# A change to a kernel

A Trainium2 kernel in raw Bass. Each change is traced through the code before it is run; then its result is given, and at the end why.

## The inputs

From the reference program:

~~~python
D_MODEL = 1024
BATCH = 1
SEQ = 512
DEPTH = 1
N_MEM = 256
D_MIX = D_MODEL
D_A = D_MIX // 4
D_B = D_MIX // 4
D_C = D_MIX // 2
H_A = 4
H_B = 4
H_C = 4
DH_A = D_A // H_A
DH_B = D_B // H_B
DH_C = D_C // H_C
CHUNK = 128
CONV_B = 31
CONV_C = 4
CONV_F = 3
N_XHEADS = 4
DH_X = D_MODEL // N_XHEADS
D_FF = ((8 * D_MODEL // 3 + 255) // 256) * 256
D_IN = 2 * D_A + 2 * D_B + 2 * D_C + 2 * H_C
RMS_EPS = 1e-6
LN_EPS = 1e-5
DEPTH_2 = 2
NSA_HEADS = 8
NSA_KV_GROUPS = 2
NSA_HPG = NSA_HEADS // NSA_KV_GROUPS
NSA_HEAD_DIM = 64
NSA_WIDTH = NSA_HEADS * NSA_HEAD_DIM
NSA_KV_WIDTH = NSA_KV_GROUPS * NSA_HEAD_DIM
NSA_N_KV = 6
CMP_BLOCK = 32
CMP_STRIDE = 16
SEL_BLOCK = 64
SEL_TOP_N = 16
WINDOW = 512
NSA_QBLOCK = 64
POOL_WINDOWS = (2, 4, 8, 16)
POOL_GROUPS = len(POOL_WINDOWS)
POOL_WIDTH = D_MODEL - NSA_WIDTH
POOL_GROUP_DIM = POOL_WIDTH // POOL_GROUPS
A_IN = NSA_WIDTH + NSA_N_KV * NSA_KV_WIDTH + 3 * NSA_HEADS + POOL_WIDTH
GLA_HEADS = 4
GLA_KEY_WIDTH = D_MODEL // 2
def setup_inputs(seed=0):
    out = dict(first_inputs(seed))
    for name, value in second_inputs(seed + 1).items():
        if name != "x":
            out[name + "_2"] = value
    return out
def setup_inputs(seed=0):
    import zlib
    import numpy as np
    out = dict(_drawn_inputs(seed))
    spreads = {}
    factors = {'b_igate': 64.0,
     'ln_a_g': 8.0,
     'ln_a_b': 8.0,
     'conv_b_b': 4.263,
     'gn_b_g': 8.0,
     'gn_b_b': 8.0,
     'conv_c_b': 3.972,
     'hn_c_g': 7.498,
     'skip_c': 8.0,
     'norm_x_g': 8.0,
     'norm_mem_g': 8.0,
     'norm_ffn_g': 4.052,
     'conv_f_b': 5.231,
     'a_cmp_pos_2': 7.066,
     'a_cmp_b1_2': 39.956,
     'c_gate_b_2': 5.258}
    for name, (base, spread) in spreads.items():
        noise = np.random.default_rng([zlib.crc32(name.encode()), seed]).standard_normal(out[name].shape)
        drawn = base * np.exp(spread * noise) if base else spread * noise
        out[name] = __import__('jax').numpy.asarray(drawn.astype(out[name].dtype))
    for name, factor in factors.items():
        out[name] = (out[name] * factor).astype(out[name].dtype)
    return out
~~~

## The kernel

This version passes the check below. Parts that the changes do not touch are left out, as marked.

~~~python
from contextlib import ExitStack
import numpy as np
import concourse.bass as bass
from concourse import mybir
F32 = mybir.dt.float32
F32R = mybir.dt.float32r
ACT = mybir.ActivationFunctionType
ALU = mybir.AluOpType
AX = mybir.AxisListType
P = 128
D = 1024
S = 512
MEM = 256
KC = D // P
# ... lines 15 to 17 left out
HID = 4096
GROUPS = HID // P // KC
CONV_B, CONV_C, CONV_F = 31, 4, 3
RING = 4
TILE = KC * P
RMS_EPS, LN_EPS = 1e-6, 1e-5
ALPHA = 4.0 ** 0.25
# ... lines 25 to 28 left out
STAGES = [("mix_in", 17), ("mem_kv", 16), ("mix_out", 8), ("xq", 8), ("xo", 8),
          ("glu0", 24), ("glu1", 24), ("glu2", 20),
          ("nsa_in", 15), ("nsa_out", 8), ("mlp_a", 64), ("gla_in", 25), ("gla_out", 8), ("mlp_b", 64)]
START, END = {}, {}
_at = 0
for _name, _n in STAGES:
    START[_name], END[_name] = _at, _at + _n
    _at += _n
N_TILES = _at
NORMS = ["mix", "mem", "xat", "ffn", "fin", "ln1a", "ln2a", "ln1b", "ln2b"]
LAYER_NORMS = NORMS[5:]
HALF = KC // 2
# ... lines 41 to 66 left out
def weight_stream(i):
# ... lines 68 to 70 left out
    def add(w, cols, k0=0, kc=KC):
# ... lines 72 to 113 left out
    def mlp(layer):
        for g in range(GROUPS):
# ... lines 116 to 201 left out
def memory_map(nc):
# ... lines 203 to 233 left out
    arena = fill(at, [("sq", [2, S]), ("xt", [2, S]), ("rstd", [S]), ("mean", [S])])
# ... lines 235 to 272 left out
class Program:
    def __init__(self, nc, ctx, dram):
        self.nc, self.ctx, self.dram = nc, ctx, dram
        self.m = memory_map(nc)
        self.acc = ctx.enter_context(nc.psum_tensor("acc", [P, RING, 512], F32))[:]
# ... lines 278 to 281 left out
    def sem(self, name):
        if name not in self.sems:
            self.sems[name] = self.ctx.enter_context(self.nc.semaphore(name))
        return self.sems[name]
# ... lines 286 to 293 left out
class Own:
    def __init__(self, engine, sem, base=0):
        self.engine, self.sem, self.base, self.n = engine, sem, base, 0
    def mark(self, instruction):
        instruction.then_inc(self.sem, 1)
        self.n += 1
        return self.n
    def settle(self, n=None):
        self.engine.wait_ge(self.sem, self.base + (self.n if n is None else n))
    def link(self, instruction):
        self.mark(instruction)
        self.settle()
# ... lines 306 to 309 left out
def tensor_program(pr, pe):
    nc, m, acc, misc, sem = pr.nc, pr.m, pr.acc, pr.misc, pr.sem
# ... lines 312 to 314 left out
    def claim(t):
        pe.wait_ge(sem("weights_split"), t + 1)
        if not isinstance(t, int) or t >= RING:
            pe.wait_ge(sem("tile_out"), t - RING + 1)
    def dense(t, slot, hi, lo, kc=KC, n=S, ready=None, first=1):
        claim(t)
        out = acc[:, slot, 0:n]
        for k in range(kc):
            if ready:
                pe.wait_ge(sem(ready), first + k)
# ... lines 325 to 327 left out
        last.then_inc(sem("tile_done"), 1)
    def opening(t0, first_tile, norm):
        slots = [(first_tile + j) % RING for j in range(3)]
        for j in range(3):
            claim(t0 + j)
        for k in range(KC):
            pe.wait_ge(sem("norm_ready"), chunks_before(norm) + k + 1)
            for slot in slots:
                out = acc[:, slot]
# ... lines 337 to 339 left out
                if k == KC - 1:
                    last.then_inc(sem("tile_done"), 1)
    def tokens(t0, width, hi, lo, blocks):
        per = TILE // width
        tiles = KC // per
        pe.wait_ge(sem("tile_out"), t0)
        for j in range(tiles):
            claim(t0 + j)
            w_hi, w_lo = (m[w][:, (t0 + j) % RING].rearrange("p k n -> p (k n)") for w in ("w_hi", "w_lo"))
            for b in range(blocks):
                per_bank = 512 // width
                first, final = b % per_bank == 0, b % per_bank == per_bank - 1
                out = acc[:, (t0 + b // per_bank) % RING, blk(b % per_bank, width)]
                for i in range(per):
                    k = j * per + i
                    mm(out, hi[:, k, blk(b)], w_hi[:, blk(i, width)], start=k == 0 and first, stop=False)
# ... lines 356 to 358 left out
            last.then_inc(sem("tile_done"), 1)
    def stage(name, hi, lo, n, at=0, width=S, norm=None, ready=None):
        if norm:
            opening(START[name], START[name], norm)
        for i in range(3 if norm else 0, n):
            t = START[name] + at + i
# ... lines 365 to 384 left out
    for half in range(2):
        tokens(START["mem_kv"] + 8 + 4 * half, 512, m["mn_hi"], m["mn_lo"], MEM // P)
# ... lines 387 to 462 left out
    stage("mix_out", y_hi, y_lo, KC, ready="y_ready")
    sum_squares("xat")
    stage("xq", x_hi, x_lo, KC, norm="xat")
    def x_scores(head):
        for tb in range(TB):
            i = 4 * head + tb
            if i == 0:
                pe.wait_ge(sem("tile_out"), END["xq"])
# ... lines 471 to 477 left out
    for head in range(4):
# ... lines 479 to 488 left out
        for e in range(2):
# ... lines 490 to 492 left out
            for mb in range(2):
                last = mm(acc[:, c % 4, :], m["mem_v"][:, mb, blk(c)], m["pt_x"][:, mb], start=mb == 0, stop=mb == 1)
            last.then_inc(sem("xa_o"), 1)
    pe.wait_ge(sem("xa_y"), KC)
    stage("xo", y_hi, y_lo, KC)
    sum_squares("ffn")
    def glu_group(g, t0, n):
        opening(t0, START["glu0"], "ffn")
        for j in range(3, 2 * n):
            dense(t0 + j, (START["glu0"] + j) % RING, x_hi, x_lo)
        for c in range(KC):
            j = 2 * n + c
            dense(t0 + j, (START["glu0"] + j) % RING, y_hi, y_lo, kc=n,
                  ready="glu_hidden" if c == 0 else None, first=8 * g + 1)
    with pe.Fori(0, 2) as g:
        glu_group(g, g * 24 + START["glu0"], 8)
    glu_group(2, START["glu2"], 6)
    sum_squares("fin")
    stage("nsa_in", x_hi, x_lo, 5, norm="fin")
    tokens(START["nsa_in"] + 5, 256, x_hi, x_lo, TB)
# ... lines 513 to 532 left out
    pe.wait_ge(sem("tile_out"), START["nsa_in"] + 11)
# ... lines 534 to 549 left out
    pe.wait_ge(sem("tile_out"), END["nsa_in"])
    def n_scores(i, tb):
# ... lines 552 to 555 left out
        mm(acc[:, tb % 2, 0:n], m["q_n"][blk(g, 64), c, blk(tb)], m["k_br"][blk(g, 64), br, 0:n], start=True, stop=False)
        mm(acc[:, tb % 2, tb * P:n], ident, pr.view("causal_neg"), start=False, stop=True)\
# ... lines 558 to 560 left out
    for i in range(16):
# ... lines 562 to 573 left out
        out = acc[blk(g, 64), 2 + c % 2]
# ... lines 575 to 588 left out
    def normed_stage(name, norm):
        for c in range(KC):
            if c == HALF + 1:
                sum_features(norm, 0)
            dense(START[name] + c, (START[name] + c) % RING, y_hi, y_lo)
        sum_features(norm, 1)
        sum_squares(norm)
    def mlp_group(name, g, norm, hidden, next_norm=None):
        t0 = g * 16 + START[name]
        opening(t0, START[name], norm)
        for j in range(3, 16):
            slot = (START[name] + j) % RING
            if j < 8:
                dense(t0 + j, slot, x_hi, x_lo)
            else:
                if next_norm and j == 8 + HALF + 1:
                    sum_features(next_norm, 0)
                dense(t0 + j, slot, y_hi, y_lo, ready=hidden if j == 8 else None, first=g * 8 + 1)
# ... lines 607 to 609 left out
    def mlp(name, norm, hidden, next_norm):
        with pe.Fori(0, GROUPS - 1) as g:
            mlp_group(name, g, norm, hidden)
        mlp_group(name, GROUPS - 1, norm, hidden, next_norm)
    normed_stage("nsa_out", "ln1a")
    mlp("mlp_a", "ln1a", "mlp_a_hidden", "ln2a")
    stage("gla_in", x_hi, x_lo, 9, norm="ln2a")
    gate_w2 = pr.view("gate_w2").rearrange("p (h n) -> p h n", h=4)
    pe.wait_ge(sem("tile_out"), START["gla_in"] + 1)
    for head in range(4):
        mm(misc[:, head, :], gate_w2[0:16, head], m["a_g"][0:16], start=True, stop=True).then_inc(sem("gla_z"), 1)
    for half in range(2):
        tokens(START["gla_in"] + 9 + 4 * half, 512, x_hi, x_lo, TB)
# ... lines 623 to 642 left out
    def gla_out(head):
# ... lines 644 to 647 left out
        for n in range(8):
            for e in range(2):
                at = e * 256 + n // 2 * 64
                out = acc[:, 2 * (head % 2) + n % 2, at:at + 64]
# ... lines 652 to 655 left out
    def gla_sum(head):
        for e in range(2):
            pe.wait_ge(sem("gla_sq"), 2 * head + 2)
            last = mm(acc[:, 2 * ((head + 1) % 2), :], ones, m["sq"][:, e], start=e == 0, stop=e == 1)
        last.then_inc(sem("gla_ss"), 1)
    gla_local(0)
    pe.wait_ge(sem("tile_out"), END["gla_in"])
    for head in range(4):
        gla_out(head)
# ... lines 665 to 668 left out
    normed_stage("gla_out", "ln1b")
    mlp("mlp_b", "ln1b", "mlp_b_hidden", "ln2b")
def scalar_program(pr, act):
    nc, m, acc, misc, sem = pr.nc, pr.m, pr.acc, pr.misc, pr.sem
    f = nc.scalar.activation
    z = m["z"]
    own = Own(act, sem("act_step"))
    def out(t, slot, dst, func=ACT.Copy, src=None, **more):
        act.wait_ge(sem("tile_done"), t + 1)
        f(dst, acc[:, slot] if src is None else src, func, **more).then_inc(sem("tile_out"), 1)
    def out_wide(t, last, dst, func=ACT.Copy, src=None):
        act.wait_ge(sem("tile_done"), last + 1)
        f(dst, acc[:, t % RING] if src is None else src, func).then_inc(sem("tile_out"), 1)
    def rsqrt(dst, src, scale, eps, name):
        own.link(f(dst, src, ACT.Ln, bias=eps, scale=scale))
        f(dst, dst, ACT.Exp, scale=-0.5).then_inc(sem(name), 1)
    def square(name, k, src, n=S):
# ... lines 686 to 716 stand in the diff
        act.wait_ge(sem("norm_added"), chunks_before(name) + KC)
        f(m["sq"][:, 0], misc[:, 0, :], ACT.Square, scale=1.0 / D).then_inc(sem("ln_mean_out"), 1)
        act.wait_ge(sem("ln_var"), i + 1)
        rsqrt(m["rstd"], m["rstd"], 1.0, LN_EPS, "norm_rstd")
        bias, at = name[:3] + "_b", KC * (name[3] == "b")
        for k in range(KC):
            act.wait_ge(sem("ln_scaled"), KC * i + k + 1)
            b = pr.col(bias, at + k)
# ... lines 725 to 737 stand in the diff
        square("mix", k, m["h"])
    rms_rstd("mix")
    act.wait_ge(sem("mem_in"), 16)
    for k in range(KC):
        square("mem", k, m["mem_in"], MEM)
    rms_rstd("mem", MEM)
    act.wait_ge(sem("par_in"), 16)
    act.wait_ge(sem("tile_done"), 1)
    own.mark(f(z[0:4, 0], acc[0:4, 0], ACT.Identity, bias=pr.col("b_igate", 0, 4)))
    out(0, 0, z[0:4, 1], src=acc[32:36, 0])
    for c in range(4):
        out(1 + c, (1 + c) % RING, m["xc"][:, c, CONV_C - 1:])
    for c in range(2):
        out(5 + c, (5 + c) % RING, m["b_in"][:, c, CONV_B - 1:])
    for c in range(2):
        out(7 + c, (7 + c) % RING, z[:, 2 + c], ACT.Sigmoid)
    for c in range(4):
        out(9 + c, (9 + c) % RING, m["oc_gate"][:, c], ACT.Sigmoid)
    for i in range(2):
        out_wide(13 + i, 14, m["v_tok"][:, 2 * i:2 * i + 2], ACT.Gelu,
                 src=acc[:, (13 + i) % RING].rearrange("p (b n) -> p b n", b=2))
# ... lines 759 to 764 left out
    own.link(f(fr, fr, ACT.Identity, bias=pr.col("b_fgate", 0, 4)))
    own.link(f(rt, fr, ACT.Abs))
    own.link(f(rt, rt, ACT.Exp, scale=-1.0))
# ... lines 768 to 771 left out
    f(m["row_em"][0:4], m["row_em"][0:4], ACT.Exp, scale=-1.0).then_inc(sem("row_em"), 1)
    for c in range(8):
        t = START["mem_kv"] + c
        out(t, t % RING, m["mem_k"][:, c], src=acc[:, t % RING, 0:MEM])
    for half in range(2):
        t = START["mem_kv"] + 8 + 4 * half
        out_wide(t, t + 3, m["mem_v"][:, 0, blk(half, 512)])
        f(m["mem_v"][:, 1, blk(half, 512)], acc[:, (t + 1) % RING], ACT.Copy).then_inc(sem("tile_out"), 3)
    act.wait_ge(sem("g_turned"), 1)
    f(m["g_col"], misc[:, 3, 0:16].rearrange("p (b h) -> p b h", b=TB), ACT.Copy).then_inc(sem("g_col"), 1)
# ... lines 782 to 796 left out
    for c in range(2):
        act.wait_ge(sem("std_scaled"), c + 1)
        f(m["conv_b"][:, c], m["conv_b"][:, c], ACT.Silu, scale=pr.col("gn_b_g", c), bias=pr.col("gn_b_b", c))\
            .then_inc(sem("conv_b_act"), 1)
    for head in range(4):
        for x, dst in enumerate((m["q_c"], m["k_c"], m["v_c"])):
            act.wait_ge(sem("qkv"), 3 * head + x + 1)
            src = misc[:, x, :] if x < 2 else misc[:, x, :].rearrange("p (b n) -> p b n", b=TB)
            f(dst, src, ACT.Copy).then_inc(sem("qkv_out"), 1)
        for sb in range(TB):
            act.wait_ge(sem("gap"), 4 * head + sb + 1)
            w = m["w_c"][:, sb, sb * P:]
            f(w, w, ACT.Exp, scale=-1.0).then_inc(sem("w_exp"), 1)
        act.wait_ge(sem("cell_sum"), head + 1)
        f(m["cell"][:, head], misc[:, 2, :], ACT.Copy).then_inc(sem("cell_out"), 1)
    act.wait_ge(sem("den_added"), 4)
    f(m["row_den"][0:4], m["row_den"][0:4], ACT.Abs).then_inc(sem("den_abs"), 1)
    for i in range(2, 6):
        std(i, m["cell"][:, i - 2])
# ... lines 816 to 822 stand in the diff
    def x_exp(head):
        for tb in range(TB):
            act.wait_ge(sem("xa_max"), 4 * head + tb + 1)
            if head >= 2:
                act.wait_ge(sem("xa_turned"), head - 1)
            f(m["p_x"][:, head % 2, tb], misc[:, tb % 2, 0:MEM], ACT.Exp, scale=1.0 / 16, bias=m["xa_neg"][:, tb:tb + 1],
              accum_out=m["xa_sum"][:, tb:tb + 1]).then_inc(sem("xa_exp"), 1)
    x_exp(0)
    for head in range(4):
        if head < 3:
            x_exp(head + 1)
# ... lines 834 to 841 stand in the diff
            act.wait_ge(sem("glu_conv"), g * 8 + (j + 1))
# ... lines 843 to 864 stand in the diff
    act.dma_start(m["small2"], pr.dram["small2"]).then_inc(sem("small2_in"), 16)
    act.dma_start(m["w_cmp"], pr.dram["w_cmp"]).then_inc(sem("w_cmp_in"), 16)
    t0 = START["nsa_in"]
    out(t0, t0 % RING, m["gate_f"][0:24], ACT.Sigmoid, src=acc[0:24, t0 % RING])
    for dst, j in ((m["k_cmp"][:, 0], 1), (m["k_cmp"][:, 1], 2), (m["k_br"][:, 0], 3), (m["k_br"][:, 1], 4)):
        out(t0 + j, (t0 + j) % RING, dst)
    for i in range(2):
        out_wide(t0 + 5 + i, t0 + 6, m["v_br"].rearrange("p r b n -> p b r n")[:, 2 * i:2 * i + 2],
                 src=acc[:, (t0 + 5 + i) % RING].rearrange("p (b r n) -> p b r n", b=2, r=2))
    for c in range(4):
        out(t0 + 7 + c, (t0 + 7 + c) % RING, m["q_n"][:, c])
    for c in range(4):
        out(t0 + 11 + c, (t0 + 11 + c) % RING, m["u_n"][:, c, 16:])
    act.wait_ge(sem("gates_turned"), 1)
    f(m["gate_t"], misc[:, 2, 0:P].rearrange("p (b n) -> p b n", b=TB)[:, :, 0:24], ACT.Copy).then_inc(sem("gate_t"), 1)
# ... lines 880 to 884 left out
    f(m["kc"][:, 0:N_CMP], misc[:, 3, 0:N_CMP], ACT.Copy).then_inc(sem("cmp_kv_out"), 1)
    act.wait_ge(sem("cmp_kv"), 2)
    f(m["vc"][0:N_CMP], misc[0:N_CMP, 2, 256:384], ACT.Copy).then_inc(sem("cmp_kv_out"), 1)
    for g in range(2):
        act.wait_ge(sem("cmp_gap"), g + 1)
        e = m["e_c"][:, g, :, 0:N_CMP]
        f(e, e, ACT.Exp, scale=0.125).then_inc(sem("cmp_exp"), 1)
    for g in range(2):
        for c in range(4):
            act.wait_ge(sem("cmp_turned"), 4 * g + c + 1)
            f(m["pct%d" % g][0:N_CMP, c], misc[0:N_CMP, c, :], ACT.Copy).then_inc(sem("cmp_pt"), 1)
    def n_exp(i, tb):
# ... lines 897 to 900 left out
        f(m["p_n"][:, i % 2, tb, 0:n], acc[:, tb % 2, 0:n], ACT.Exp, scale=0.125, bias=m["n_neg"][:, i % 2, tb:tb + 1],
          accum_out=m["n_sum"][:, i % 2, tb:tb + 1]).then_inc(sem("n_exp"), 1)
    act.wait_ge(sem("cmp_turned"), 8)
    for tb in range(TB):
        n_exp(0, tb)
    for i in range(16):
        if i < 15:
            n_exp(i + 1, 0)
            n_exp(i + 1, 1)
        for sb in range(TB):
            act.wait_ge(sem("n_turned"), 4 * i + sb + 1)
            if i:
                act.wait_ge(sem("n_o"), i)
            f(m["pt_n"][:, sb, sb * P:], misc[:, sb, sb * P:], ACT.Copy).then_inc(sem("n_pt"), 1)
        if i < 15:
            n_exp(i + 1, 2)
            n_exp(i + 1, 3)
# ... lines 918 to 941 stand in the diff
    for c in range(4):
        out(t0 + 1 + c, (t0 + 1 + c) % RING, m["q_g"][:, c])
    for c in range(4):
        out(t0 + 5 + c, (t0 + 5 + c) % RING, m["k_g"][:, c])
    gz, gt, gb = m["gz"], m["gt"], m["gb"]
    for head in range(4):
        act.wait_ge(sem("gla_z"), head + 1)
        if head:
            act.wait_ge(sem("gla_k"), head)
        own.link(f(gz, misc[:, head, :], ACT.Identity, bias=pr.col("gate_b", head)))
        own.link(f(gt, gz, ACT.Abs))
        own.link(f(gt, gt, ACT.Exp, scale=-1.0))
        f(gt, gt, ACT.Ln, bias=1.0).then_inc(sem("gla_ln"), 1)
        act.wait_ge(sem("gla_b"), head + 1)
        f(gz, gb, ACT.Exp, scale=1.0 / 16).then_inc(sem("gla_exp"), 1)
        f(gt, gb, ACT.Exp, scale=-1.0 / 16).then_inc(sem("gla_exp"), 1)
        own.mark(f(m["decay"][:, head], gb.rearrange("p (n c) -> p n c", c=GLA_CHUNK)[:, :, GLA_CHUNK - 1],
                   ACT.Exp, scale=1.0 / 16))
        act.wait_ge(sem("gla_rest"), head + 1)
        f(gz, gz, ACT.Exp, scale=1.0 / 16).then_inc(sem("gla_exp"), 1)
        if head % 2:
            t = t0 + 9 + 4 * (head // 2)
            for b in range(TB):
                out_wide(t + b, t + 3, m["v_g"][:, b, blk(head // 2, 512)])
    for c in range(KC):
        out(t0 + 17 + c, (t0 + 17 + c) % RING, m["r_g"][:, c], ACT.Silu)
    def gla_kd(head):
        act.wait_ge(sem("gla_turned"), head + 1)
        f(m["kd_tok"], misc[:, 3, :].rearrange("p (b n) -> p b n", b=TB), ACT.Copy).then_inc(sem("gla_kd"), 1)
    gla_kd(0)
    for head in range(4):
        act.wait_ge(sem("gla_o"), head + 1)
        if head:
            act.wait_ge(sem("gla_y"), 2 * head)
        for odd in range(2):
            def chunks(a):
                return a.rearrange("p e (b odd c) -> p e b odd c", odd=2, c=GLA_CHUNK)[:, :, :, odd]
            src = acc[:, 2 * (head % 2) + odd, :].rearrange("p (e b c) -> p e b c", e=2, c=GLA_CHUNK)
            f(chunks(m["sq"]), src, ACT.Square).then_inc(sem("gla_sq"), 1)
            f(chunks(m["o_g"]), src, ACT.Copy).then_inc(sem("gla_o_out"), 1)
        act.wait_ge(sem("gla_ss"), head + 1)
# ... lines 983 to 989 stand in the diff
    v = nc.vector
    z, h, xt = m["z"], m["h"], m["xt"]
    own = Own(dve, sem("dve_step"))
    def split(src, hi, lo, name, step=own):
        step.link(v.tensor_copy(hi, src))
        v.tensor_tensor(lo, src, bf(hi), ALU.subtract).then_inc(sem(name), 1)
    def add_squares(name, k, n=S):
        if k == 0:
            return
        before = chunks_before(name)
        dve.wait_ge(sem("norm_sq"), before + k + 1)
        total, sq = m["sum_sq"][:, 0:n], m["sq"][:, :, 0:n]
        if k == 1:
            if before:
                dve.wait_ge(sem("norm_summed"), NORMS.index(name))
# ... lines 1005 to 1008 left out
    def rms(name, src, gain, hi, lo, n=S, keep=False):
        def place(k):
            return src[:, k] if keep else xt[:, k % 2, 0:n]
        def scale(k):
            return own.mark(v.scalar_tensor_tensor(place(k), src[:, k], pr.col(gain, k), m["rstd"][:, 0:n],
                                                   ALU.mult, ALU.mult))
        before = chunks_before(name)
        dve.wait_ge(sem("norm_rstd"), NORMS.index(name) + 1)
        scaled = scale(0)
        for k in range(KC):
            own.settle(scaled)
            high = own.mark(v.tensor_copy(hi[:, k], place(k)))
            if k + 1 < KC:
                if k:
                    dve.wait_ge(sem("norm_ready"), before + k)
                scaled = scale(k + 1)
            own.settle(high)
            v.tensor_tensor(lo[:, k], place(k), bf(hi[:, k]), ALU.subtract).then_inc(sem("norm_ready"), 1)
    def residual_rms(name, add):
        for k in range(KC):
            add(k)
# ... lines 1030 to 1043 stand in the diff
                own.link(v.tensor_tensor(total, h[:, 0], h[:, 1], ALU.add))
            elif k < HALF - 1:
                own.link(v.tensor_tensor(total, total, h[:, k], ALU.add))
            else:
                v.tensor_tensor(total, total, h[:, k], ALU.add).then_inc(sem("ln_sum"), 1)
        dve.wait_ge(sem("ln_mean_out"), 3 * i + 1)
        for k in range(HALF):
            v.tensor_tensor(h[:, k], h[:, k], mean, ALU.subtract).then_inc(sem("ln_centred"), 1)
        for k in range(HALF, KC):
            shifted = own.mark(v.scalar_tensor_tensor(h[:, k], h[:, k], prescale, mean, ALU.mult, ALU.subtract))
        own.mark(v.scalar_tensor_tensor(total, mean, -float(HALF), total, ALU.mult, ALU.add))
        for k in range(1, HALF):
            add_squares(name, k)
# ... lines 1057 to 1063 stand in the diff
                v.tensor_tensor(total, total, h[:, k], ALU.add).then_inc(sem("ln_sum"), 1)
            add_squares(name, k)
        gain, at = name[:3] + "_g", KC * (name[3] == "b")
        dve.wait_ge(sem("norm_summed"), NORMS.index(name) + 1)
        dve.wait_ge(sem("ln_mean_out"), 3 * i + 3)
        v.scalar_tensor_tensor(m["rstd"], misc[:, 1, :], 1.0 / D, m["sq"][:, 0], ALU.mult, ALU.subtract)\
            .then_inc(sem("ln_var"), 1)
        def centre(k):
            return own.mark(v.tensor_tensor(h[:, k], h[:, k], mean, ALU.subtract))
        last_norm = name == LAYER_NORMS[-1]
        outs = 1 if last_norm else 2
        before = KC * 2 * i
        centred = [centre(k) for k in range(3)]
        dve.wait_ge(sem("norm_rstd"), NORMS.index(name) + 1)
        def rest(k):
            dve.wait_ge(sem("ln_out"), before + 2 * (k + 1))
            v.tensor_tensor(m["x_lo"][:, k], h[:, k], bf(m["x_hi"][:, k]), ALU.subtract).then_inc(sem("norm_ready"), 1)
        for k in range(KC):
            own.settle(centred[k])
            if k >= 2:
                dve.wait_ge(sem("ln_out"), before + outs * (k - 1))
            v.scalar_tensor_tensor(xt[:, k % 2], h[:, k], pr.col(gain, at + k), m["rstd"], ALU.mult, ALU.mult)\
                .then_inc(sem("ln_scaled"), 1)
            if k + 3 < KC:
                centred.append(centre(k + 3))
            if k and not last_norm:
# ... lines 1090 to 1104 stand in the diff
    dve.wait_ge(sem("par_in"), 16)
    rms("mix", h, "norm_mix_g", m["x_hi"], m["x_lo"])
    for k in range(1, KC):
        add_squares("mem", k, MEM)
    rms("mem", m["mem_in"], "norm_mem_g", m["mn_hi"], m["mn_lo"], MEM)
    own.mark(v.memset(m["xc"][:, :, 0:CONV_C - 1], 0.0))
    own.mark(v.memset(m["b_in"][:, :, 0:CONV_B - 1], 0.0))
    dve.wait_ge(sem("const_in"), 16)
    dve.wait_ge(sem("small1_in"), 16)
    ws = pr.view("wsT").rearrange("p (h t) -> p h t", h=4)
    dve.wait_ge(sem("norm_ready"), 2 * KC)
    own.mark(v.memset(xt[0:4, 1], 1.0))
    own.settle()
    for head in range(4):
        own.mark(v.tensor_tensor(ws[:, head], ws[:, head], pr.view("tri01"), ALU.mult))
    def conv_step(dst, src, w, bias):
# ... lines 1121 to 1123 left out
    dve.wait_ge(sem("tile_out"), 5)
    before = own.n
    for j in range(CONV_C):
        for c in range(4):
            if j:
                own.settle(before + 4 * (j - 1) + c + 1)
            step = conv_step(m["xconv"][:, c], m["xc"][:, c, j:j + S], pr.col("conv_c_w", 4 * j + c),
                             pr.col("conv_c_b", c) if j == 0 else None)
            if j < CONV_C - 1:
                own.mark(step)
            else:
                step.then_inc(sem("xconv_pre"), 1)
    dve.wait_ge(sem("tile_out"), 9)
    for c in range(2):
        own.mark(v.tensor_tensor(m["b_in"][:, c, CONV_B - 1:], m["b_in"][:, c, CONV_B - 1:], z[:, 2 + c], ALU.mult))
    dve.wait_ge(sem("tile_out"), 15)
    for tb in range(TB):
        own.mark(v.bn_stats(m["v_stats"][:, tb], m["v_tok"][:, tb]))
    own.settle()
    for tb in range(TB):
        last = v.bn_aggr(m["v_mv"][:, tb], m["v_stats"][:, tb])
        if tb < TB - 1:
            own.mark(last)
# ... lines 1147 to 1150 left out
    v.tensor_tensor_scan(row("row_F"), xt[0:4, 1], fr, 0.0, ALU.mult, ALU.add).then_inc(sem("rows"), 1)
# ... lines 1152 to 1159 left out
    for tb in range(TB):
        own.mark(v.tensor_scalar(vt[:, tb], vt[:, tb], mv[:, tb, 0:1], m["v_rstd"][:, tb:tb + 1],
                                 ALU.subtract, ALU.mult))
    before = own.n - TB
    for tb in range(TB):
        own.settle(before + tb + 1)
        own.mark(v.tensor_tensor(vt[:, tb], vt[:, tb], pr.view("ln_a_g"), ALU.mult))
    for tb in range(TB):
        own.settle(before + TB + tb + 1)
        last = v.tensor_tensor(vt[:, tb], vt[:, tb], pr.view("ln_a_b"), ALU.add)
    last.then_inc(sem("v_a_ready"), 1)
    before = own.n
    for j in range(CONV_B):
        for c in range(2):
            if j:
                own.settle(before + 2 * (j - 1) + c + 1)
            elif c == 0:
                own.settle()
            step = conv_step(m["conv_b"][:, c], m["b_in"][:, c, j:j + S], pr.col("conv_b_w", 2 * j + c),
                             pr.col("conv_b_b", c) if j == 0 else None)
            if j < CONV_B - 1:
                own.mark(step)
            else:
                step.then_inc(sem("conv_b"), 1)
    for c in range(2):
        dve.wait_ge(sem("gating"), c + 1)
        own.link(v.tensor_tensor(xt[:, c], m["u_a"][:, c], misc[:, c, :], ALU.mult))
        split(xt[:, c], m["y_hi"][:, c], m["y_lo"][:, c], "y_ready")
# ... lines 1188 to 1196 left out
    for c in range(2):
        dve.wait_ge(sem("conv_b_act"), c + 1)
        own.link(v.tensor_copy(xt[:, c], m["conv_b"][:, c]))
        split(xt[:, c], m["y_hi"][:, 2 + c], m["y_lo"][:, 2 + c], "y_ready")
# ... lines 1201 to 1227 left out
            .then_inc(sem("cell_ready"), 1)
    dve.wait_ge(sem("cell_ready"), 4)
    def cell_final(i):
        head = i - 2
        cell = m["cell"][:, head]
        x = xt[:, i % 2]
        dve.wait_ge(sem("std_rstd"), i + 1)
        v.scalar_tensor_tensor(x, cell, pr.col("hn_c_g", head), ring[i % 2], ALU.mult, ALU.mult)\
            .then_inc(sem("std_scaled"), 1)
        dve.wait_ge(sem("std_scaled"), i + 1)
        own.link(v.scalar_tensor_tensor(x, m["xconv"][:, head], pr.col("skip_c", head), x, ALU.mult, ALU.add))
        own.link(v.tensor_tensor(x, x, m["oc_gate"][:, head], ALU.mult))
        split(x, m["y_hi"][:, 4 + head], m["y_lo"][:, 4 + head], "y_ready")
    for i in range(2, 6):
        centre(i, m["cell"][:, i - 2])
        if i >= 4:
# ... lines 1244 to 1250 stand in the diff
        own.link(v.tensor_reduce(m["xa_max"][:, tb:tb + 1], misc[:, tb % 2, 0:MEM], AX.X, ALU.max))
        v.tensor_scalar(m["xa_neg"][:, tb:tb + 1], m["xa_max"][:, tb:tb + 1], -1.0 / 16, None, ALU.mult)\
            .then_inc(sem("xa_max"), 1)
    def x_norm(head, tb):
        dve.wait_ge(sem("xa_exp"), 4 * head + tb + 1)
        own.link(v.reciprocal(m["xa_sum"][:, tb:tb + 1], m["xa_sum"][:, tb:tb + 1]))
        p = m["p_x"][:, head % 2, tb]
        v.tensor_scalar(p, p, m["xa_sum"][:, tb:tb + 1], None, ALU.mult).then_inc(sem("xa_p"), 1)
    def x_out(head):
        for c in (2 * head, 2 * head + 1):
            dve.wait_ge(sem("xa_o"), c + 1)
            split(acc[:, c % 4, :], m["y_hi"][:, c], m["y_lo"][:, c], "xa_y")
    x_max(0, 0)
    for i in range(16):
        if i < 15:
            x_max((i + 1) // 4, (i + 1) % 4)
        x_norm(i // 4, i % 4)
# ... lines 1268 to 1281 stand in the diff
        def scalar(view, j):
            if isinstance(g, int):
                return view[:, 8 * g + j:8 * g + j + 1]
            return view[:, j:j + 9][:, bass.ds(g * 8, 1)]
        for j in range(n):
            t = t0 + 2 * j
            slot = (START["glu0"] + 2 * j) % RING
            src, dst = m["g_in"][:, j % 2], m["g_act"][:, j % 2]
            dve.wait_ge(sem("tile_out"), t + 1)
            step.link(v.tensor_scalar(dst, src[:, 0:S], scalar(conv_w[:, 0], j), scalar(conv_bias, j),
                                      ALU.mult, ALU.add))
            step.link(v.scalar_tensor_tensor(dst, src[:, 1:S + 1], scalar(conv_w[:, 1], j), dst, ALU.mult, ALU.add))
            v.scalar_tensor_tensor(dst, src[:, 2:S + 2], scalar(conv_w[:, 2], j), dst, ALU.mult, ALU.add)\
                .then_inc(sem("glu_conv"), 1)
            dve.wait_ge(sem("glu_gelu"), g * 8 + (j + 1))
            dve.wait_ge(sem("tile_out"), t + 2)
# ... lines 1298 to 1306 stand in the diff
            for c in range(KC):
                add(c)
    with dve.Fori(0, 2) as g:
        glu_group(g, g * 24 + START["glu0"], 8, Own(dve, sem("glu_step"), g * 32))
    glu_group(2, START["glu2"], 6, Own(dve, sem("glu_tail_step")), "fin")
    rms("fin", h, "final_g", m["x_hi"], m["x_lo"], keep=True)
    t0 = START["nsa_in"]
    pos = pr.view("cmp_pos").rearrange("p (i j) -> p i j", i=2)
    own.mark(v.memset(m["u_n"][:, :, 0:16], 0.0))
    for i in range(2):
        dve.wait_ge(sem("tile_out"), t0 + 2 + i)
        halves = m["k_cmp"][:, i].rearrange("p (b j) -> p b j", j=CMP_STRIDE)
        for half in range(2):
            j = blk(half, CMP_STRIDE)
            v.tensor_tensor(m["blocks"][:, i, :, j], halves[:, half:half + N_CMP],
                            pos[:, i, j].unsqueeze(1).to_broadcast([P, N_CMP, CMP_STRIDE]), ALU.add)\
# ... lines 1323 to 1347 left out
    dve.wait_ge(sem("tile_out"), END["nsa_in"])
    inv = pr.view("pool_inv").rearrange("p (g t) -> p g t", g=4)
    for g in range(4):
# ... lines 1351 to 1362 left out
        own.mark(v.tensor_tensor(u[:, 16:32], other[:, 0:16], u[:, 16:32], ALU.subtract))
        v.scalar_tensor_tensor(u[:, 32:], src[:, 32:], 1.0 / 2 ** (g + 1), u[:, 32:], ALU.mult, ALU.subtract)\
            .then_inc(sem("pool_r"), 1)
    def n_max(i, tb):
        n = (tb + 1) * P
        dve.wait_ge(sem("n_scores"), 4 * i + tb + 1)
        own.link(v.tensor_reduce(m["n_max"][:, i % 2, tb:tb + 1], acc[:, tb % 2, 0:n], AX.X, ALU.max))
# ... lines 1370 to 1380 left out
    def n_y(c):
        dve.wait_ge(sem("n_o"), 4 * c + 4)
        split(acc[:, 2 + c % 2, :], m["y_hi"][:, c], m["y_lo"][:, c], "n_y")
    for tb in range(TB):
        n_max(0, tb)
    for i in range(16):
        if i < 15:
            n_max(i + 1, 0)
            n_max(i + 1, 1)
        if i % 4 == 0 and i:
            n_y(i // 4 - 1)
        n_final(i)
        if i < 15:
            n_max(i + 1, 2)
            n_max(i + 1, 3)
    n_y(3)
# ... lines 1397 to 1408 stand in the diff
                dve.wait_ge(sem("tile_out"), t + 1)
# ... lines 1410 to 1423 stand in the diff
    per_chunk = gb.rearrange("p (n c) -> p n c", c=GLA_CHUNK)
    for head in range(4):
        dve.wait_ge(sem("gla_ln"), head + 1)
        own.link(v.scalar_tensor_tensor(gz, gz, 0.0, gt, ALU.min, ALU.subtract))
        v.tensor_tensor_scan(gb, pr.view("keep"), gz, 0.0, ALU.mult, ALU.add).then_inc(sem("gla_b"), 1)
        dve.wait_ge(sem("gla_exp"), 3 * head + 2)
        own.mark(v.tensor_tensor(m["kt_g"][:, head], m["k_g"][:, head], gt, ALU.mult))
        own.mark(v.scalar_tensor_tensor(m["q_g"][:, head], m["q_g"][:, head], float(P) ** -0.5, gz, ALU.mult, ALU.mult))
        own.settle()
        v.tensor_tensor(gz.rearrange("p (n c) -> p n c", c=GLA_CHUNK),
                        per_chunk[:, :, GLA_CHUNK - 1:].to_broadcast([P, 8, GLA_CHUNK]), per_chunk, ALU.subtract)\
            .then_inc(sem("gla_rest"), 1)
        dve.wait_ge(sem("gla_exp"), 3 * head + 3)
        v.tensor_tensor(m["k_g"][:, head], m["k_g"][:, head], gz, ALU.mult).then_inc(sem("gla_k"), 1)
    dve.wait_ge(sem("tile_out"), END["gla_in"])
# ... lines 1439 to 1444 left out
            i = 7 * head + n
            dve.wait_ge(sem("gla_update"), i + 1)
            if n:
                dve.wait_ge(sem("gla_state"), i)
            v.scalar_tensor_tensor(m["state"][:, n + 1], m["state"][:, n], m["decay"][:, head, n:n + 1],
                                   misc[:, 1 + i % 2, 0:256], ALU.mult, ALU.add).then_inc(sem("gla_state"), 1)
    gla_local(0)
    for head in range(4):
        if head < 3:
            gla_local(head + 1)
        dve.wait_ge(sem("gla_rstd"), head + 1)
        dve.wait_ge(sem("gla_o_out"), 2 * head + 2)
        for e in range(2):
            c = 2 * head + e
            x = xt[:, e]
# ... lines 1460 to 1466 stand in the diff
    def split(slot, t, turn):
        pool.wait_ge(sem("weights_in%d" % slot), turn * 16)
        if not isinstance(t, int) or t >= RING:
            pool.wait_ge(sem("tile_done"), t - RING + 1)
        pool.sem_inc(sem("tile_claimed"), 1)
        hi = m["w_hi"][:, slot].rearrange("p k n -> p (k n)")
        nc.gpsimd.tensor_scalar(hi, m["raw"][:, slot], 1.0, 0.0, ALU.mult, ALU.add).then_inc(sem("weights_high"), 1)
        pool.wait_ge(sem("weights_high"), t + 1)
        nc.gpsimd.tensor_tensor(m["w_lo"][:, slot].rearrange("p k n -> p (k n)"), m["raw"][:, slot], bf(hi),
                                ALU.subtract).then_inc(sem("weights_split"), 1)
    for slot in range(RING):
        split(slot, slot, 1)
    with pool.Fori(1, N_TILES // RING) as r:
        for slot in range(RING):
            split(slot, r * RING + slot, r + 1)
    for slot in range(N_TILES % RING):
        split(slot, N_TILES // RING * RING + slot, N_TILES // RING + 1)
def sync_program(pr, sp):
    m, sem, dram = pr.m, pr.sem, pr.dram
    for half in range(2):
        k = blk(half, HALF)
# ... lines 1488 to 1492 left out
    for slot in range(RING):
# ... lines 1494 to 1496 left out
        for slot in range(RING):
# ... lines 1498 to 1500 left out
    for slot in range(N_TILES % RING):
# ... lines 1502 to 1543 left out
~~~

## The check

Each version is built for the chip and then run in the instruction-level simulator with its race detector on. The run must end, and the outputs must be finite and agree with the reference within bounds. A version can fail by a data race, a semaphore race, a deadlock, NaN or inf, wrong values, a read of memory that it has not written, or a refusal by the build. The simulator fills memory that was never written with NaN and refuses most reads of bytes that still belong to an earlier tile.

## Change 1, to the kernel above

~~~diff
--- before.py
+++ after.py
@@ -686,31 +686,28 @@
         if k >= 2:
             act.wait_ge(sem("norm_added"), chunks_before(name) + k - 1)
         f(m["sq"][:, k % 2, 0:n], src[:, k], ACT.Square).then_inc(sem("norm_sq"), 1)
+    def logs():
+        nc.scalar.preload_act_table_set("natural_log_exp_and_others")
     def rms_rstd(name, n=S):
+        logs()
         act.wait_ge(sem("norm_summed"), NORMS.index(name) + 1)
         rsqrt(m["rstd"][:, 0:n], misc[:, 1, 0:n], 1.0 / D, RMS_EPS, "norm_rstd")
-    def residual_rms(name, resid, first, take_out):
+    def residual_rms(name, t0):
+        logs()
         for k in range(KC):
-            take_out(k)
-            if k:
-                act.wait_ge(sem(resid), first + k - 1)
-                square(name, k - 1, m["h"])
-        act.wait_ge(sem(resid), first + KC - 1)
-        square(name, KC - 1, m["h"])
+            act.wait_ge(sem("tile_out"), t0 + k + 1)
+            square(name, k, m["h"])
         rms_rstd(name)
-    def residual_ln(name, resid, first, take_out):
+    def residual_ln(name, t0):
+        logs()
         i = LAYER_NORMS.index(name)
-        for k in range(HALF + 1):
-            take_out(k)
         act.wait_ge(sem("ln_mean"), 2 * i + 1)
         f(m["mean"], misc[:, 0, :], ACT.Copy, scale=1.0 / (HALF * P)).then_inc(sem("ln_mean_out"), 1)
         for k in range(HALF):
             act.wait_ge(sem("ln_centred"), HALF * i + k + 1)
             square(name, k, m["h"])
         for k in range(HALF, KC):
-            if k > HALF:
-                take_out(k)
-            act.wait_ge(sem(resid), first + k)
+            act.wait_ge(sem("tile_out"), t0 + k + 1)
             square(name, k, m["h"])
         act.wait_ge(sem("ln_mean"), 2 * i + 2)
         f(m["mean"], misc[:, 0, :], ACT.Copy, scale=1.0 / D).then_inc(sem("ln_mean_out"), 1)
@@ -725,13 +722,6 @@
             f(m["h"][:, k], m["xt"][:, k % 2], ACT.Identity, bias=b).then_inc(sem("ln_out"), 1)
             if name != LAYER_NORMS[-1]:
                 f(m["x_hi"][:, k], m["xt"][:, k % 2], ACT.Identity, bias=b).then_inc(sem("ln_out"), 1)
-    def stage_out(name, resid):
-        def take_out(k):
-            t = START[name] + k
-            if k >= RING:
-                act.wait_ge(sem(resid), k - RING + 1)
-            out(t, t % RING, z[:, t % RING])
-        return take_out
     act.dma_start(m["small1"], pr.dram["small1"]).then_inc(sem("small1_in"), 16)
     for k in range(KC):
         act.wait_ge(sem("x_in%d" % (k // HALF)), 16)
@@ -816,7 +806,7 @@
         if i >= 3:
             std_rstd(i - 1)
     std_rstd(5)
-    residual_rms("xat", "mix_resid", 1, stage_out("mix_out", "mix_resid"))
+    residual_rms("xat", START["mix_out"])
     for c in range(KC):
         t = START["xq"] + c
         out(t, t % RING, m["q_x"][:, c])
@@ -834,8 +824,9 @@
         act.wait_ge(sem("xa_turned"), head + 1)
         for mb in range(2):
             f(m["pt_x"][:, mb], misc[:, 2 + mb, :], ACT.Copy).then_inc(sem("xa_pt"), 1)
-    residual_rms("ffn", "xo_resid", 1, stage_out("xo", "xo_resid"))
+    residual_rms("ffn", START["xo"])
     def glu_group(g, t0, n, norm=None):
+        act.wait_ge(sem("tile_out"), t0)
         for j in range(n):
             t = t0 + 2 * j
             slot = (START["glu0"] + 2 * j) % RING
@@ -843,22 +834,11 @@
             out(t, slot, m["g_in"][:, j % 2, CONV_F - 1:])
             act.wait_ge(sem("glu_conv"), g * 8 + (j + 3))
             f(m["g_act"][:, j % 2], m["g_act"][:, j % 2], ACT.Gelu).then_inc(sem("glu_gelu"), 1)
-            if j < 2:
-                act.wait_ge(sem("glu_resid"), g * 8 + 2)
-            else:
+            if j >= 2:
                 act.wait_ge(sem("glu_hidden"), g * 8 + (j - 1))
             out(t + 1, (slot + 1) % RING, z[:, (slot + 1) % RING])
-        def take_out(c):
-            t = t0 + 2 * n + c
-            slot = (START["glu0"] + 2 * n + c) % RING
-            if c >= RING:
-                act.wait_ge(sem("glu_resid"), g * 8 + (2 + c - RING + 1))
-            out(t, slot, z[:, slot])
         if norm:
-            residual_rms(norm, "glu_resid", 2 + g * 8 + 1, take_out)
-        else:
-            for c in range(KC):
-                take_out(c)
+            residual_rms(norm, t0 + 2 * n)
     with act.Fori(0, 2) as g:
         glu_group(g, g * 24 + START["glu0"], 8)
     glu_group(2, START["glu2"], 6, "fin")
@@ -918,24 +898,21 @@
     for g in range(4):
         act.wait_ge(sem("pool_o"), g + 1)
         f(m["u_n"][:, g, 16:], misc[:, g, :], ACT.Copy, scale=pr.col("pool_scale", g)).then_inc(sem("pool_out"), 1)
-    residual_ln("ln1a", "nsa_resid", 1, stage_out("nsa_out", "nsa_resid"))
+    residual_ln("ln1a", START["nsa_out"])
     def mlp(name, norm):
-        hidden, resid = sem(name + "_hidden"), sem(name + "_resid")
-        def mlp_out(g, j):
-            t, slot = g * 16 + (START[name] + j), (START[name] + j) % RING
-            if j < 4:
-                act.wait_ge(resid, g * 8 + (j + 5))
-            elif j < 12:
-                act.wait_ge(hidden, g * 8 + (j - 3))
-            else:
-                act.wait_ge(resid, g * 8 + (8 + j - 8 - RING + 1))
-            out(t, slot, z[:, slot], ACT.Relu if j < 8 else ACT.Copy)
+        hidden = sem(name + "_hidden")
+        def up(g):
+            for j in range(8):
+                t, slot = g * 16 + (START[name] + j), (START[name] + j) % RING
+                if j == 0:
+                    act.wait_ge(sem("tile_out"), t)
+                if j >= RING:
+                    act.wait_ge(hidden, g * 8 + (j - RING + 1))
+                out(t, slot, z[:, slot], ACT.Relu)
         with act.Fori(0, GROUPS - 1) as g:
-            for j in range(16):
-                mlp_out(g, j)
-        for j in range(8):
-            mlp_out(GROUPS - 1, j)
-        residual_ln(norm, name + "_resid", 8 * GROUPS + 1, lambda c: mlp_out(GROUPS - 1, 8 + c))
+            up(g)
+        up(GROUPS - 1)
+        residual_ln(norm, START[name] + 16 * (GROUPS - 1) + 8)
     mlp("mlp_a", "ln2a")
     t0 = START["gla_in"]
     out(t0, t0 % RING, m["a_g"][0:16], src=acc[0:16, t0 % RING])
@@ -983,7 +960,7 @@
         rsqrt(m["rstd"], acc[:, 2 * ((head + 1) % 2), :], 1.0 / 256, LN_EPS, "gla_rstd")
         if head < 3:
             gla_kd(head + 1)
-    residual_ln("ln1b", "gla_resid", 1, stage_out("gla_out", "gla_resid"))
+    residual_ln("ln1b", START["gla_out"])
     mlp("mlp_b", "ln2b")
 def vector_program(pr, dve):
     nc, m, acc, misc, sem = pr.nc, pr.m, pr.acc, pr.misc, pr.sem
@@ -1030,14 +1007,14 @@
             if k >= 2:
                 add_squares(name, k - 1)
         add_squares(name, KC - 1)
-    def residual_ln(name, resid, first, prescale, add):
+    def residual_ln(name, t0, prescale, add):
         i = LAYER_NORMS.index(name)
         total, mean = m["sum_h"], m["mean"]
         for k in range(HALF):
             add(k)
             if k == 0:
                 continue
-            dve.wait_ge(sem(resid), first + k)
+            dve.wait_ge(sem("tile_out"), t0 + k + 1)
             if k == 1:
                 if i:
                     dve.wait_ge(sem("ln_mean"), 2 * i)
@@ -1057,7 +1034,7 @@
         own.settle()
         for k in range(HALF, KC):
             add(k, plain=True)
-            dve.wait_ge(sem(resid), first + k)
+            dve.wait_ge(sem("tile_out"), t0 + k + 1)
             if k < KC - 1:
                 own.link(v.tensor_tensor(total, total, h[:, k], ALU.add))
             else:
@@ -1090,15 +1067,17 @@
                 rest(k - 1)
         if not last_norm:
             rest(KC - 1)
-    def stage_add(name, resid, scale=1.0):
+    def take(t, slot, c, scale=1.0):
+        dve.wait_ge(sem("tile_out"), t)
+        dve.wait_ge(sem("tile_done"), t + 1)
+        if scale == 1.0:
+            v.tensor_tensor(h[:, c], acc[:, slot], h[:, c], ALU.add).then_inc(sem("tile_out"), 1)
+        else:
+            v.scalar_tensor_tensor(h[:, c], h[:, c], scale, acc[:, slot], ALU.mult, ALU.add).then_inc(sem("tile_out"), 1)
+    def stage_add(name, scale=1.0):
         def add(k, plain=False):
             t = START[name] + k
-            dve.wait_ge(sem("tile_out"), t + 1)
-            if scale == 1.0 or plain:
-                v.tensor_tensor(h[:, k], h[:, k], z[:, t % RING], ALU.add).then_inc(sem(resid), 1)
-            else:
-                v.scalar_tensor_tensor(h[:, k], h[:, k], scale, z[:, t % RING], ALU.mult, ALU.add)\
-                    .then_inc(sem(resid), 1)
+            take(t, t % RING, k, 1.0 if plain else scale)
         return add
     for k in range(1, KC):
         add_squares("mix", k)
@@ -1244,7 +1223,7 @@
             cell_final(i - 2)
     cell_final(4)
     cell_final(5)
-    residual_rms("xat", stage_add("mix_out", "mix_resid"))
+    residual_rms("xat", stage_add("mix_out"))
     rms("xat", h, "norm_x_g", m["x_hi"], m["x_lo"])
     def x_max(head, tb):
         dve.wait_ge(sem("xa_scores"), 4 * head + tb + 1)
@@ -1268,14 +1247,11 @@
         if i % 4 == 3 and i > 3:
             x_out(i // 4 - 1)
     x_out(3)
-    residual_rms("ffn", stage_add("xo", "xo_resid"))
+    residual_rms("ffn", stage_add("xo"))
     rms("ffn", h, "norm_ffn_g", m["x_hi"], m["x_lo"])
     for b in range(2):
         v.memset(m["g_in"][:, b, 0:CONV_F - 1], 0.0).then_inc(sem("glu_conv"), 1)
     dve.wait_ge(sem("norm_ready"), chunks_before("ffn") + KC)
-    for b in range(2):
-        v.memset(xt[:, b, 0:1], 0.0).then_inc(sem("glu_resid"), 1)
-    dve.wait_ge(sem("glu_resid"), 2)
     conv_w = pr.view("conv_f_w").rearrange("p (j f) -> p j f", j=CONV_F)
     conv_bias = pr.view("conv_f_b")
     def glu_group(g, t0, n, step, norm=None):
@@ -1298,9 +1274,7 @@
             step.link(v.tensor_tensor(xt[:, j % 2], dst, z[:, (slot + 1) % RING], ALU.mult))
             split(xt[:, j % 2], m["y_hi"][:, j], m["y_lo"][:, j], "glu_hidden", step)
         def add(c):
-            dve.wait_ge(sem("tile_out"), t0 + (2 * n + c + 1))
-            slot = (START["glu0"] + 2 * n + c) % RING
-            v.tensor_tensor(h[:, c], h[:, c], z[:, slot], ALU.add).then_inc(sem("glu_resid"), 1)
+            take(t0 + 2 * n + c, (START["glu0"] + 2 * n + c) % RING, c)
         if norm:
             residual_rms(norm, add)
         else:
@@ -1397,12 +1371,12 @@
     for g in range(4):
         dve.wait_ge(sem("pool_out"), g + 1)
         split(m["u_n"][:, g, 16:], m["y_hi"][:, 4 + g], m["y_lo"][:, 4 + g], "n_y")
-    residual_ln("ln1a", "nsa_resid", 1, ALPHA, stage_add("nsa_out", "nsa_resid", ALPHA))
+    residual_ln("ln1a", START["nsa_out"], ALPHA, stage_add("nsa_out", ALPHA))
     def mlp(name, norm):
-        hidden, resid = name + "_hidden", name + "_resid"
+        hidden = name + "_hidden"
         for k in range(KC):
-            v.tensor_scalar(h[:, k], h[:, k], ALPHA, None, ALU.mult).then_inc(sem(resid), 1)
-        dve.wait_ge(sem(resid), KC)
+            own.mark(v.tensor_scalar(h[:, k], h[:, k], ALPHA, None, ALU.mult))
+        own.settle()
         def up(g, step):
             for j in range(8):
                 t, slot = g * 16 + (START[name] + j), (START[name] + j) % RING
@@ -1410,14 +1384,13 @@
                 step.link(v.tensor_tensor(xt[:, j % 2], z[:, slot], z[:, slot], ALU.mult))
                 split(xt[:, j % 2], m["y_hi"][:, j], m["y_lo"][:, j], hidden, step)
         def down(g, c):
-            dve.wait_ge(sem("tile_out"), g * 16 + (START[name] + 8 + c + 1))
-            v.tensor_tensor(h[:, c], h[:, c], z[:, (START[name] + 8 + c) % RING], ALU.add).then_inc(sem(resid), 1)
+            take(g * 16 + (START[name] + 8 + c), (START[name] + 8 + c) % RING, c)
         with dve.Fori(0, GROUPS - 1) as g:
             up(g, Own(dve, sem(name + "_step"), g * 16))
             for c in range(KC):
                 down(g, c)
         up(GROUPS - 1, own)
-        residual_ln(norm, resid, 8 * GROUPS + 1, 1.0, lambda c, plain=False: down(GROUPS - 1, c))
+        residual_ln(norm, START[name] + 16 * (GROUPS - 1) + 8, 1.0, lambda c, plain=False: down(GROUPS - 1, c))
     mlp("mlp_a", "ln2a")
     t0 = START["gla_in"]
     gz, gt, gb = m["gz"], m["gt"], m["gb"]
@@ -1460,7 +1433,7 @@
             own.link(v.scalar_tensor_tensor(x, m["o_g"][:, e], pr.col("gla_g", e), m["rstd"], ALU.mult, ALU.mult))
             own.link(v.tensor_tensor(x, x, m["r_g"][:, c], ALU.mult))
             split(x, m["y_hi"][:, c], m["y_lo"][:, c], "gla_y")
-    residual_ln("ln1b", "gla_resid", 1, ALPHA, stage_add("gla_out", "gla_resid", ALPHA))
+    residual_ln("ln1b", START["gla_out"], ALPHA, stage_add("gla_out", ALPHA))
     mlp("mlp_b", "ln2b")
 def gpsimd_program(pr, pool):
     nc, m, sem = pr.nc, pr.m, pr.sem
~~~

### Trace

1. Hunks in order.
   - ACT helpers: `logs()` issues `preload_act_table_set`. `residual_rms` and `residual_ln` take `t0`, drop the copies into `z` and wait on `tile_out`. `stage_out` goes.
   - ACT call sites: `mix_out`, `xo`, glu, `nsa_out`, both MLPs and `gla_out`. glu gains `act.wait_ge(sem("tile_out"), t0)`, and MLP `up` gains a wait at j == 0.
   - DVE: `residual_ln` waits on `tile_out`. `take` reads `acc[:, slot]`, adds into `h` and increments `tile_out`. `stage_add` and the glu and MLP adds use it.
   - DVE: two one-column memsets of `xt` with their `glu_resid` counts go. The ALPHA scaling moves to `dve_step`. The `*_resid` semaphores go from all printed code.

2. Numbers. Stage starts are mix_in 0, mem_kv 17, mix_out 33, xq 41, xo 49, glu0 57, glu1 81, glu2 105, nsa_in 125, nsa_out 140, mlp_a 148. GROUPS = 4096/128/8 = 4.

3. Does `tile_out` still count exactly one per tile, in order? Up to mem_kv only ACT increments it in the printed lines. Eight `out` calls bring 17 to 25, then each half adds 1 + 3, giving 33. The first take has t = 33: `dve.wait_ge(sem("tile_out"), t)` needs every ACT increment so far, then `tile_done` >= 34. It raises the count to 34. The next take waits for 34, its own completed increment, and so on to 41. DVE increments are therefore serial and follow ACT's.

4. Can ACT increment while DVE increments are pending, so that a wait is met by the wrong one? Each return to ACT is checked.
   - xq: `residual_rms("xat", 33)` waits for 34 to 41 before `out(41, ...)`.
   - glu0: the waits after xo reach 57, and `tile_out` >= t0 is met. In group g=1, t0 = 81 requires all eight takes of tiles 73 to 80. For glu2, t0 = 105.
   - nsa_in: `residual_rms("fin", 105 + 12)` waits up to 125.
   - mlp_a: `residual_ln` waits for k = 4..7, ending at 148. `up(g)` waits for t = 148, 164, 180, 196.
   - gla_in: `residual_ln` with t0 = 148 + 48 + 8 = 204 waits up to 212, which is END of mlp_a.
   - mlp_b follows the same form.
   All increments are totally ordered, so each wait value names one increment. No semaphore race here.

5. PSUM hand-over. `claim(t)` waits for `tile_out` >= t - 3, meaning tile t-4, the previous owner of that bank, has been read. The increment rides on DVE's reading instruction itself. The Trainium skill's PSUM page says that an engine-attached update fires on completion. DVE reads only after `tile_done`, so PE and DVE never meet in a bank. ACT reads none of these eight tiles now.

6. Operand legality. `tensor_tensor(h, acc, h)` and `scalar_tensor_tensor(h, h, scale, acc)` each have one PSUM input and one SBUF input, fp32, output SBUF. The PSUM page allows VectorE at most one tensor input from PSUM, so both stand. The plain path in the second half of `residual_ln` gives scale 1.0. h was already multiplied by ALPHA there, so the algebra matches the earlier form.

7. RAW on h. In the MLP, does `down(0, c)` read scaled h? The eight scalings are marked on `own`, and `own.settle()` waits for them. `down(1, c)` reads what `down(0, c)` wrote, and its wait on `tile_out` covers that increment. In `residual_ln`, `total = h0 + h1` follows `tile_out` >= t0 + 2. ACT's squares for k >= 4 follow t0 + k + 1, and those for k < 4 follow `ln_centred`. Closed.

8. Is z overwritten early in the MLP? Slots are (START + j) % 4.
   - j = 4: the wait `hidden` >= 8g + 1 follows DVE's linked read of j = 0.
   - j = 7: the wait is 8g + 4.
   - j = 0..3 of group g+1: the last readers are j = 4..7 of group g. DVE read them with `step.link`, which settles before the takes, and ACT waits for the takes through `tile_out` >= t.
   - First group: `tile_done` for the first tile needs PE's `norm_ready` waits, so DVE has left the norm.
   Closed.

9. z in glu. For j >= 2, `glu_hidden` >= 8g + j - 1 covers the reader of j - 2. For j < 2 of a later group, `tile_out` >= t0 covers the readers j = 6, 7. For g = 0, the dropped `glu_resid` >= 2 only followed the xt memsets. Nothing stages xo in z any more, and the tile needs `norm_ready`. `g_in` at g = 1, j = 0 waits for `glu_conv` >= 9 = 2 + 7, conv 6, its last reader. Closed.

10. xt and y after the dropped waits. At glu group g+1, j = 0, the DVE writes `xt[:, 0]`. The last `lo` reads of group g incremented `glu_hidden`, and PE's first down tile waits for all n of them. `take` waits for that tile's `tile_done`, so the reads are finished. The final take also shows that PE is done with `y_hi` and `y_lo`. Before g = 0, the retained wait on `norm_ready` covers the last xt reads. The memset columns were only counters: `xt[:, j % 2]` is fully written before `split` reads it. Closed.

11. Deadlock in the layer-norm stage, nsa_out. PE dense 4 needs tile_out 141, which take 0 supplies. PE then calls `sum_features(norm, 0)` before c = 5. The printed side is DVE's takes 0..3 and their sums up to `ln_sum`, none needing tile 4. ACT copies the mean, DVE centres, and ACT squares and DVE adds alternate. Take 4 then needs `tile_done` for tile 4, already issued. Tiles 5 to 7 claim 142 to 144, all supplied by takes 1 to 3. In the MLP's last group, dense 12 claims t0 + 9, take 0 of the down half, and `sum_features` comes at j = 13, the same shape. ACT owes no copy in this interval. The body of `sum_features` is left out, but it is unchanged.

12. Deadlock in `residual_rms`. At k = 2, DVE takes tile 2 and then waits for square 1. ACT square 1 needs only t0 + 2. Square 2 needs `norm_added` from square 1, which DVE has just added. At k = 7 the final `add_squares(KC - 1)` follows ACT's square 7 after t0 + 8. PE claims at most four ahead. It ends.

13. Loops. Waits in `Fori` are affine in g, as the printed `t + 1` waits already were. Inside the MLP `Fori`, `Own` still counts 16 per trip (two links per j), matching base g * 16. In glu it counts 4 * 8 = 32, matching g * 32. The scalings use outer `own`, outside the loop.

14. `preload_act_table_set("natural_log_exp_and_others")`. The ScalarE page names this set as holding exp and ln, and cheap functions are in every set. It has no tile operand or semaphore. Whether the builder has that method cannot be read from the printed lines. Any later Gelu or Silu needs its own load, which the ScalarE page says is placed by the compiler back end.

15. Removed semaphores. No printed line of PE, GpSimd or the sync queue waits on a `*_resid` name. Some sync lines are left out and unchanged, and nothing visible needs one. The small2 DMA on ACT still follows the fin takes, hence the glu convolutions that come before them on DVE.

16. Forecast. No fault follows from the printed code. The riskiest new access is DVE's read of `acc` with its shared `tile_out` increment. It is closed by `dve.wait_ge(sem("tile_out"), t)` on one side and ACT's waits up to t0 + 8, or at the next group's first tile, on the other. The remaining doubt lies with the preload call and the left-out lines. A pass is expected.

Verdict before the run: it passes the check (chance of passing: 86 in 100).

### Result

The version passed the check. It also gave the right result on a Trainium2 chip.

## Why change 1 passed

A near version failed with a semaphore race:

~~~text
SemaphoreRace: Activation (I-675) increments semaphore 121:tile_out from 81 to 82 and is not ordered after PE (I-6819)'s wait for it >= 81, which can be met by DVE (I-3142) (incremented it to 81) and also by this update: on hardware the wait may pass after either.
~~~

From that version to this one:

~~~diff
--- before.py
+++ after.py
@@ -827,4 +827,5 @@
     residual_rms("ffn", START["xo"])
     def glu_group(g, t0, n, norm=None):
+        act.wait_ge(sem("tile_out"), t0)
         for j in range(n):
             t = t0 + 2 * j
@@ -904,4 +905,6 @@
             for j in range(8):
                 t, slot = g * 16 + (START[name] + j), (START[name] + j) % RING
+                if j == 0:
+                    act.wait_ge(sem("tile_out"), t)
                 if j >= RING:
                     act.wait_ge(hidden, g * 8 + (j - RING + 1))
~~~

Moving the evacuation to DVE gives `tile_out` two writers: ACT's `out` and DVE's `take`. The place that could most easily break is the return from DVE's takes to ACT's copies inside the loops.

At glu group g = 1, t0 = 81. `opening` claims tiles 81 to 83, which need `tile_out` of only 78, 79 and 80. Tile 81 can therefore finish while DVE's take of tile 80, the one that makes 81, is still pending.

Without `act.wait_ge(sem("tile_out"), t0)`, ACT's `out` waits on `tile_done` and on `glu_conv` >= 9, which conv 6 of the group before satisfies. ACT may then increment early. The message shows this: ACT's 81 to 82 update could also meet PE's wait for >= 81. That wait is likely `claim(84)`, since 84 - 4 + 1 = 81. Tiles 80 and 84 share slot 0, so PE could overwrite a bank DVE has not read (not run on a chip).

The rule is in the message: a wait must not be satisfiable by either of two unordered increments. With the wait, ACT's increment follows DVE's. In the MLP, `act.wait_ge(sem("tile_out"), t)` at j == 0 does the same at 164, 180 and 196; no message names that site. In the other direction `take` opens with `dve.wait_ge(sem("tile_out"), t)`.

The trace in hindsight. The forecast was right. Step 4 decided it: it asked whether ACT could increment while DVE increments were pending, and checked t0 = 81 and the MLP values 148, 164, 180 and 196, which recount correctly. It did not spell out that `opening` lets PE finish tile 81 before take 80, so it checked the waits without showing what fails without them.

Step 14 left open whether the builder has `preload_act_table_set`; the result settles that it builds and runs. Step 11 rested on the left-out body of `sum_features`, and step 15 on left-out sync lines; the simulator pass shows no deadlock there, and the chip run gave the right result.

To carry over. When a change gives one counting semaphore a second incrementing engine, check at every hand-over, loop trips after the first included, that the engine taking over increments only after the other's last count, or after the waits that the other's pending counts are to meet; waiting for its own input is not enough if the producer may run ahead by the ring depth.
